# A change to a kernel

A Trainium2 kernel in Tile. Each change is traced through the code before it is run; then its result is given, and at the end why.

## The inputs

From the reference program:

~~~python
D_MODEL = 1024
BATCH = 1
SEQ = 256
DEPTH = 1
DEC_BATCH = 1
DEC_SEQ = 512
PAST_LEN = 128
MIX_WIDTH = D_MODEL
ATTN_WIDTH = MIX_WIDTH // 2
HEAD_DIM = 64
N_HEADS = ATTN_WIDTH // HEAD_DIM
N_KV_HEADS = 2
KV_GROUP = N_HEADS // N_KV_HEADS
KV_WIDTH = N_KV_HEADS * HEAD_DIM
WINDOW = 128
ATTN_BLOCK = 128
HG_WIDTH = MIX_WIDTH - ATTN_WIDTH
HG_EXPAND = 128
HG_HEADS = HG_WIDTH // HG_EXPAND
HG_DK = HG_EXPAND
HG_DV = HG_WIDTH // HG_HEADS
HG_KDIM = HG_HEADS * HG_DK
HG_CHUNK = 64
D_FF = 2816
ALPHA = (2.0 * DEPTH) ** 0.25
BETA_INIT = (8.0 * DEPTH) ** -0.25
EPS = 1e-5
IN_SIZES = (ATTN_WIDTH, KV_WIDTH, KV_WIDTH, HG_KDIM, HG_KDIM, HG_KDIM, HG_WIDTH, HG_WIDTH)
IN_COLS = ATTN_WIDTH + 2 * KV_WIDTH + 3 * HG_KDIM + 2 * HG_WIDTH
kernel_name = "hymba_swa_hgrn2_macaron_deepnorm_encoder"
_drawn_inputs = setup_inputs
def setup_inputs(seed: int = 0) -> dict:
    key = jax.random.key(seed)
    ks = jax.random.split(key, 16)
    f32 = jnp.float32
    nrm = lambda k, shp, s: jax.random.normal(k, shp, f32) * s
    x_prompt = jax.random.normal(ks[0], (BATCH, SEQ, D_MODEL), f32)
    x_sample = jax.random.normal(ks[1], (DEC_BATCH, DEC_SEQ, D_MODEL), f32)
    ln_g = 1.0 + nrm(ks[2], (DEPTH, 3, D_MODEL), 0.02)
    ln_b = nrm(ks[3], (DEPTH, 3, D_MODEL), 0.02)
    ffn_w13 = nrm(ks[4], (DEPTH, 2, D_MODEL, 2 * D_FF), D_MODEL ** -0.5)
    ffn_w2 = nrm(ks[5], (DEPTH, 2, D_FF, D_MODEL), BETA_INIT * D_FF ** -0.5)
    col_scale = jnp.concatenate([
        jnp.ones((ATTN_WIDTH + KV_WIDTH,), f32),
        jnp.full((KV_WIDTH,), BETA_INIT, f32),
        jnp.ones((3 * HG_KDIM,), f32),
        jnp.full((HG_WIDTH,), BETA_INIT, f32),
        jnp.ones((HG_WIDTH,), f32)])
    w_in = nrm(ks[6], (DEPTH, D_MODEL, IN_COLS), D_MODEL ** -0.5) * col_scale
    attn_sink = nrm(ks[7], (DEPTH, N_HEADS), 0.5)
    attn_norm_g = 1.0 + nrm(ks[8], (DEPTH, ATTN_WIDTH), 0.02)
    hg_lb_fwd = nrm(ks[9], (DEPTH + 1, HG_KDIM), 0.5)
    hg_lb_bwd = nrm(ks[10], (DEPTH + 1, HG_KDIM), 0.5)
    hg_norm_g = 1.0 + nrm(ks[11], (DEPTH, HG_WIDTH), 0.02)
    w_out = nrm(ks[12], (DEPTH, MIX_WIDTH, D_MODEL), BETA_INIT * MIX_WIDTH ** -0.5)
    return {"x_prompt": x_prompt, "x_sample": x_sample, "ln_g": ln_g, "ln_b": ln_b,
            "ffn_w13": ffn_w13, "ffn_w2": ffn_w2, "w_in": w_in, "attn_sink": attn_sink,
            "attn_norm_g": attn_norm_g, "hg_lb_fwd": hg_lb_fwd, "hg_lb_bwd": hg_lb_bwd,
            "hg_norm_g": hg_norm_g, "w_out": w_out}
def setup_inputs(seed=0):
    import zlib
    import numpy as np
    out = dict(_drawn_inputs(seed))
    spreads = {}
    factors = {'attn_sink': 8.0, 'attn_norm_g': 8.0, 'hg_norm_g': 8.0}
    for name, (base, spread) in spreads.items():
        noise = np.random.default_rng([zlib.crc32(name.encode()), seed]).standard_normal(out[name].shape)
        drawn = base * np.exp(spread * noise) if base else spread * noise
        out[name] = __import__('jax').numpy.asarray(drawn.astype(out[name].dtype))
    for name, factor in factors.items():
        out[name] = (out[name] * factor).astype(out[name].dtype)
    return out
~~~

## The kernel

This version passes the check below. Parts that the changes do not touch are left out, as marked.

~~~python
from contextlib import ExitStack
import concourse.bass as bass
import concourse.tile as tile
from concourse import mybir
from concourse._compat import with_exitstack
F32 = mybir.dt.float32
F32R = mybir.dt.float32r
U8 = mybir.dt.uint8
AF = mybir.ActivationFunctionType
ALU = mybir.AluOpType
PSUM = bass.MemoryType.PSUM
P = 128
D = 1024
KT = D // P
D_FF = 2816
NF = D_FF // P
TS = 512
TP = 256
T = TS + TP
NT = T // P
NH = 8
HH = 4
ALPHA = 2.0 ** 0.25
EPS = 1e-5
Q = 32
LEVELS = [1, 2, 4, 8, 16]
SEQ_OF = [(0, 3)] * 4 + [(4, 5)] * 2
def view(t, off, dims):
    return bass.AP(t.tensor, t.offset + off, [list(t.ap[0])] + [list(d) for d in dims])
def keep_order(tc, since):
    last = {}
    for i in tc.nc.cur_bb.bb.instructions[since:]:
        if i.engine in last:
            tc.add_manual_dep(i, last[i.engine], mybir.DependencyInfo(
                mybir.DependencyClass.NoSync, mybir.DependencyReason.DATA), reason="keep_order")
        last[i.engine] = i.name
@with_exitstack
def encoder_layer(ctx: ExitStack, tc: tile.TileContext, a, y_prompt, y_sample):
    nc = tc.nc
    pe, act, dve, pool, sp = nc.tensor, nc.scalar, nc.vector, nc.gpsimd, nc.sync
    cst = ctx.enter_context(tc.tile_pool(name="cst", bufs=1))
    wp = ctx.enter_context(tc.tile_pool(name="wp", bufs=1))
    bp = ctx.enter_context(tc.tile_pool(name="bp", bufs=1))
    st = ctx.enter_context(tc.tile_pool(name="st", bufs=2))
    psA = ctx.enter_context(tc.tile_pool(name="psA", bufs=4, space=PSUM))
    psD = ctx.enter_context(tc.tile_pool(name="psD", bufs=2, space=PSUM))
    psT = ctx.enter_context(tc.tile_pool(name="psT", bufs=1, space=PSUM))
    dram = ctx.enter_context(tc.tile_pool(name="dram", bufs=1, space=bass.MemoryType.DRAM))
    x_rows = [a["x_sample"][0, t * P:(t + 1) * P, :] for t in range(4)] + \
# ... lines 50 to 52 left out
    xr = cst.tile([P, NT, D], F32, name="xr")
    ident = cst.tile([P, P], F32, name="ident")
    park = dram.tile([NT, P, D], F32, name="park")
    areaA = cst.tile([P, 3 * 4096], F32R, name="areaA")
    B = {}
    def area_b(n, dt):
        size = 3 * 2048 if n == 1 else 3 * 1024
        B[n] = cst.tile([P, size], dt, name=f"areaB{n}", tag=f"areaB{n}")
    BUFS = {"Kt": (1536, 2), "Ut": (1536, 2), "kc": (1024, 2), "Xt": (1152, 1), "P2": (1024, 1),
            "Dt": (768, 1), "P1": (768, 1), "Ft": (1536, 1), "qt": (768, 1), "nr": (384, 1), "Dc": (192, 1)}
    def buf(tag, dt=F32, n=None):
        size, count = BUFS[tag]
        t_ = bp.tile([P, size], dt, name=tag, tag=tag, bufs=count)
        return t_ if n is None else t_[:, :n]
    def halves(tag, dt=F32):
        return buf(tag, dt).rearrange("p (a b) -> p a b", a=2)
    def xT(t, hl, k, n=1):
        return view(areaA, (t % 3) * 4096 + (t // 3) * 2048 + hl * 1024 + k * P, [[1, n * P]])
    def tri(off, n=P):
        return view(areaA, off, [[4096, 3], [1, n]])
    def spot(b):
        return (areaA, b * 1024, 4096) if b < 4 else (B[1], (b - 4) * 1024, 2048) if b < 6 else (B[2], 0, 1024)
    mhalf = cst.tile([P, 6], F32, name="mhalf")
    dve.memset(mhalf, -0.5)
    def psd(name):
        return psD.tile([P, 512], F32, name=name, tag="pd")
    def pst(name, which):
        return psT.tile([P, 512], F32, name=name, tag=f"pt{which}")
    def psa(name):
        return psA.tile([P, 512], F32, name=name, tag="pa")
    def split(dst_hi, dst_lo, src):
        act.copy(dst_hi, src)
        dve.tensor_tensor(dst_lo, src, dst_hi.bitcast(F32), ALU.subtract)
    def ring():
        return wp.tile([P, 1024], F32R, name="ring", tag="ring", bufs=6)
    def block():
        return wp.tile([P, 512], F32, name="block", tag="block", bufs=BLOCKS)
    def halves_of(*srcs):
# ... lines 91 to 103 left out
        return out
    def unit(*srcs, hl=None):
        raws = halves_of(*srcs)
        hl = hl or (ring(), ring())
        for n, raw in enumerate(raws):
            split(hl[0][:, n * 512:(n + 1) * 512], hl[1][:, n * 512:(n + 1) * 512], raw)
        return hl
    def col_unit(w, c0, n=P, k0=0, kn=KT):
        return w[k0 * P:(k0 + kn) * P, c0:c0 + n].rearrange("(k p) c -> p k c", p=P)
    PASSES = ((0, 0), (0, 1), (1, 0))
    CHUNK = 8
    BLOCKS = 15
    def proj_fm_n(hls, pos):
        pos += [[] for _ in hls]
        for g in range(2):
# ... lines 119 to 129 left out
    def run(gen):
        for _ in gen:
            pass
    def proj_fm(hl):
        pos = []
        run(proj_fm_n([hl], pos))
        return pos[0]
    def each(dst, pos, op):
        for g in range(2):
            op(dst[:, g * 384:(g + 1) * 384], pos[g])
    def split_neg(dst_hi, dst_lo, src):
        act.mul(dst_hi, src, -1.0)
        dve.scalar_tensor_tensor(dst_lo, src, -1.0, dst_hi.bitcast(F32), ALU.mult, ALU.subtract)
    def turned(src, hi, lo, which, split=split):
        pt = pst("ptr", which) if which < 2 else psd("ptr")
        for k in range(4):
            pe.transpose(pt[:, k * P:(k + 1) * P], src[:, k * P:(k + 1) * P], ident)
        split(hi, lo, pt)
    def transposed(t):
        for half in range(2):
            turned(xr[:, t, half * 512:half * 512 + 512], xT(t, 0, half * 4, 4), xT(t, 1, half * 4, 4), half)
        act.mul(xr[:, t, :], xr[:, t, :], ALPHA)
    def constants_loads():
        rows = block()[:24, :P]
        sp.dma_start(rows[0:4, :], a["attn_norm_g"][0].rearrange("(j p) -> j p", p=P))
        sp.dma_start(rows[4:8, :], a["hg_norm_g"][0].rearrange("(j p) -> j p", p=P))
        sp.dma_start(rows[8:16, :], a["hg_lb_fwd"].rearrange("l (j p) -> (l j) p", p=P))
        sp.dma_start(rows[16:24, :], a["hg_lb_bwd"].rearrange("l (j p) -> (l j) p", p=P))
        mraw = block()
        sp.dma_start(mraw[:, :len(LEVELS) * Q], a["c_masks"])
        sink = cst.tile([P, NH], F32, name="sink")
        sk = a["attn_sink"][0]
        sp.dma_start(sink, bass.AP(sk.tensor, sk.offset, [[0, P], [1, NH]]))
        qsc = cst.tile([P, 4], F32, name="qsc")
        sp.dma_start(qsc, a["c_qscale"])
        return rows, mraw, sink, qsc
    def constants(rows, mraw, sink, qsc):
        k = {}
        pc = pst("pc", 0)
        pe.transpose(pc[:, :24], rows, ident[:24, :24])
        colc = cst.tile([P, 24], F32, name="colc")
        act.copy(colc, pc[:, :24])
        lbr = colc[:, 8:24].rearrange("p (d l j) -> p d l j", d=2, l=2)
        lbm = cst.tile([P, 2, HH], F32, name="lbm")
        dve.tensor_tensor(lbm, lbr[:, :, 0, :], lbr[:, :, 1, :], ALU.max)
        lbe = cst.tile([P, 2, 2, HH], F32, name="lbe")
        for l in range(2):
            dve.tensor_tensor(lbe[:, l], lbr[:, :, l, :], lbm, ALU.subtract)
        act.activation(lbe, lbe, AF.Exp)
        lbs = cst.tile([P, 2, HH], F32, name="lbs")
        dve.tensor_tensor(lbs, lbe[:, 0], lbe[:, 1], ALU.add)
        dve.reciprocal(lbs, lbs)
        lb = cst.tile([P, 2, HH], F32, name="lb")
        dve.tensor_tensor(lb, lbe[:, 0], lbs, ALU.mult)
        oml = cst.tile([P, 2, HH], F32, name="oml")
        dve.tensor_scalar(oml, lb, -1.0, 1.0, ALU.mult, ALU.add)
        noml = cst.tile([P, 2, HH], F32, name="noml")
        dve.tensor_scalar(noml, oml, -1.0, None, ALU.mult)
        masks = cst.tile([P, len(LEVELS), Q], U8, name="masks")
        dve.tensor_copy(masks.rearrange("p l c -> p (l c)"), mraw[:, :len(LEVELS) * Q])
        k.update(colc=colc, lb=lb, oml=oml, noml=noml, sink=sink, masks=masks, qsc=qsc)
        return k
    B11, B21, T2, T1, T3, B22, T4 = range(7)
    def blk(b, i):
        tl, off, dist = spot(b)
        return [view(tl, i * dist + off + hl * 512, [[1, 512]]) for hl in range(2)]
    def form(b, src, i, which, split=split):
        turned(src, *blk(b, i), which, split)
    def form_base(b, i, which):
        n, m = {B11: (0, 0), B21: (0, 512), T4: (3, 0), B22: (3, 512)}[b]
        form(b, xr[:, i + n, m:m + 512], i, which)
    def form_sums():
        pieces = [t_[:, n * 512:(n + 1) * 512] for t_ in (buf("Kt"), buf("Kt")) for n in range(3)]
        def parts(i):
            x, y = xr[:, i, :], xr[:, i + 3, :]
            return pieces[2 * i], pieces[2 * i + 1], x[:, :512], x[:, 512:], y[:, :512], y[:, 512:]
        def t1(i):
            u, v, b11, b21, b12, b22 = parts(i)
            dve.tensor_tensor(u, b11, b12, ALU.subtract)
            form(T1, u, i, 0)
        def t2(i):
            u, v, b11, b21, b12, b22 = parts(i)
            dve.scalar_tensor_tensor(v, u, -1.0, b22, ALU.mult, ALU.subtract)
            form(T2, v, i, 2)
            pool.tensor_tensor(v, b21, v, ALU.add)
        def t3(i):
            u, v, b11, b21, b12, b22 = parts(i)
            dve.tensor_tensor(u, b22, b12, ALU.subtract)
            form(T3, u, i, 2)
        def t4(i):
            form(T4, parts(i)[1], i, 2, split_neg)
        return [lambda f=f: [f(i) for i in range(3)] for f in (t1, t2, t3, t4)]
    def scale_residual(t):
        act.mul(xr[:, t, :], xr[:, t, :], ALPHA)
    def ln_sums():
        return st.tile([P, 16], F32, name="ln")
    def ln_stats(t, w, junk=None):
        x = [xr[:, t, c * 512:(c + 1) * 512] for c in range(2)]
        nm, ve, rs = [w[:, 13 + n:14 + n] for n in range(3)]
        if junk:
            dve.tensor_scalar(nm, w[:, 0:1], w[:, 1:2], -1.0 / D, ALU.add, ALU.mult)
            for c in range(2):
                act.activation(junk[c], x[c], AF.Square, bias=nm, accum_out=w[:, 2 + c:3 + c])
            pool.tensor_scalar(ve, w[:, 2:3], w[:, 3:4], 1.0 / D, ALU.add, ALU.mult)
            pool.tensor_scalar(ve, ve, EPS, None, ALU.add)
        else:
            bs = w[:, :12].rearrange("p (a b) -> p a b", a=2)
            for c in range(2):
                dve.bn_stats(bs[:, c, :], x[c])
            dve.bn_aggr(w[:, 13:15], bs)
            dve.tensor_scalar(ve, ve, EPS, None, ALU.add)
            dve.tensor_scalar(nm, nm, -1.0, None, ALU.mult)
        pool.tensor_tensor(rs, ve, mhalf[:, 0:1], ALU.pow)
        return nm, rs
    def ln_apply(t, stats, rows, n=D):
        for s_, r_, o0, o1 in ((stats[0], rows[0], ALU.add, ALU.mult), (stats[1], rows[1], ALU.mult, ALU.add)):
            for c in range(0, D, n):
                x = xr[:, t, c:c + n]
                dve.scalar_tensor_tensor(x, x, s_, r_[:, c:c + n], o0, o1)
    def ln_rows(i, place):
        out = []
        for n in "gb":
            t_ = place()
            row = a["ln_" + n][0, i, :]
            sp.dma_start(t_, bass.AP(row.tensor, row.offset, [[0, P], [1, D]]))
            out.append(t_)
        return out
    PRODUCTS = (B11, T1, T2, B21, T3, B22, T4)
    PAIR = dict(S1=-10, more=-7, A11=-5, A12=-3, A22=1)
    PAIR.update({T1: -4, B11: -2, T2: -1, B21: 0, T3: 1, B22: 2, T4: 4})
    UNIT = dict(S1=-10, more=-7, A11=-8, A12=5, A22=1)
    UNIT.update({T1: -4, B11: -5, T2: 0, T3: 2, T4: 4, B22: 6, B21: 8})
    plans = {}
    def at(slot, phase, f):
        plans.setdefault((slot, phase), []).append(f)
    def play(slot, *phases):
        for phase in phases:
            for f in plans.pop((slot, phase), ()):
                f()
    def plan_form(base, when, blocks, place):
        A11, A12, A21, A22 = blocks
        raw, out = {}, [None] * 7
        def load(n, src):
            raw[n] = block()
            sp.dma_start(raw[n], src)
        def high(b, n):
            rg = place(b)
            out[b] = rg[:, :512], rg[:, 512:1024]
            act.copy(out[b][0], raw[n])
        def low(b, n, more):
            dve.tensor_tensor(out[b][1], raw[n], out[b][0].bitcast(F32), ALU.subtract)
            if more is not None:
                add(n, more)
        def add(n, src):
            pool.dma_start(raw[n], src, accum_op=ALU.add)
        for n, src in (("S1", A22), ("A11", A11), ("A12", A12), ("A22", A22)):
            at(base + when[n], "load", lambda n=n, src=src: load(n, src))
        at(base + when["more"], "load", lambda: add("S1", A21))
        for b, n, more in ((T1, "S1", A11), (T2, "S1", A12), (B22, "S1", None), (B11, "A11", A21),
                           (T3, "A11", None), (B21, "A12", None), (T4, "A22", None)):
            at(base + when[b], "high", lambda b=b, n=n: high(b, n))
            at(base + when[b], "low", lambda b=b, n=n, more=more: low(b, n, more))
        return out
    def pair_blocks(idx, j):
        w = a["w13_t"][idx, j].rearrange("p b k c -> p b (k c)")
        A22, A11, A12, A21 = [w[:, b] for b in range(4)]
        return A11, A12, A21, A22
    def first_loads(idx, j):
        A11, A12, A21, A22 = pair_blocks(idx, j)
        out = []
        for src in (A11, A22, A12, A22, A21):
            t_ = block()
            sp.dma_start(t_, src)
            out.append(t_)
        pool.dma_start(out[1], A21, accum_op=ALU.add)
        return out
    def first_form(loaded, place):
        X, S1, A12, A22, R = loaded
        out = [None] * 7
        def put(n, src):
            rg = place(n)
            out[n] = rg[:, :512], rg[:, 512:1024]
            split(*out[n], src)
        def plus(n, dst, x, y):
            def f():
                dve.tensor_tensor(dst, x, y, ALU.add)
                put(n, dst)
            return f
        return {B11: lambda: put(B11, X), B21: lambda: put(B21, A12), T3: plus(T3, R, X, R),
                T2: plus(T2, X, R, A22), T1: lambda: put(T1, S1), B22: plus(B22, X, X, A12),
                T4: lambda: put(T4, A22)}, out
    def pair_products(ws, C, before, after, then):
        Ab, Cb, Bb = psa("pa")[:, :384], psa("pa")[:, :384], pst("pb", 0)[:, :384]
        s1, us = buf("nr"), buf("qt")
# ... lines 324 to 348 left out
    CONST = {}
    BLOCK = ((1, 2), (3, 0))
    FILLS = (1, 2) * 7
    W2R = ("kc", "kc", "P2", "Xt")
    ORD = (1, 2, 0, 2, 1, 0, 2, 0, 2, 0, 2)
    def ffn(idx, ln_idx, tail, first):
        w2 = a["ffn_w2"][0, idx]
        hT = {}
        def gate_pair(ws, before, after):
            G = halves("Ut")
            pair_products(ws, [G[:, 0, :384], G[:, 0, 384:], G[:, 1, 384:]], before, after, {
                T3: lambda: act.activation(G[:, 1, 384:], G[:, 1, 384:], AF.Silu, scale=-1.0),
                B22: lambda: act.activation(G[:, 0, :], G[:, 0, :], AF.Silu),
                T4: lambda C21: act.activation(G[:, 1, :384], C21, AF.Silu, scale=-1.0)})
            return G
        def up_pair(ws, G, H, before, after):
            def times(j, n, sign, src=None):
                c = slice(n * 384, (n + 1) * 384)
                if sign > 0:
                    dve.tensor_tensor(H[:, j, c], H[:, j, c], G[:, j, c], ALU.mult)
                else:
                    dve.scalar_tensor_tensor(H[:, j, c], H[:, j, c] if src is None else src, -1.0, G[:, j, c],
                                             ALU.mult, ALU.mult)
            pair_products(ws, [H[:, 0, :384], H[:, 0, 384:], H[:, 1, 384:]], before, after, {
                B21: lambda: times(0, 0, 1), T3: lambda: times(1, 1, -1), B22: lambda: times(0, 1, 1),
                T4: lambda C21: times(1, 0, -1, C21)})
            return H
        def plan_hidden(base, G, H, hs, sums, late=0):
            out = {}
            def base_block(b, j, n, when):
                c = slice(n * 384, (n + 1) * 384)
                out[b] = hi, lo = hs[j][:, c], hs[j][:, T + n * 384:T + (n + 1) * 384]
                at(base + when, "high", lambda: act.copy(hi, H[:, j, c]))
                at(base + when, "form", lambda: dve.tensor_tensor(lo, H[:, j, c], hi.bitcast(F32), ALU.subtract))
# ... lines 383 to 388 left out
            t2, t4 = G[:, 1, 384:], G[:, 1, :384]
            def low(b, src):
                dve.tensor_tensor(out[b][1], src, out[b][0].bitcast(F32), ALU.subtract)
            at(base + 13 + late, "form", lambda: dve.tensor_tensor(
# ... lines 393 to 395 left out
            at(base + 14 + late, "form", lambda: dve.scalar_tensor_tensor(t2, G[:, 0, :384], -1.0, H[:, 1, 384:],
                                                                  ALU.mult, ALU.subtract))
            at(base + 15 + late, "high", lambda: act.copy(out[T2][0], t2))
            at(base + 15 + late, "form", lambda: low(T2, t2))
            at(base + 15 + late, "form", lambda: dve.scalar_tensor_tensor(t4, t2, -1.0, H[:, 1, :384],
                                                                  ALU.mult, ALU.subtract))
            at(base + 16 + late, "high", lambda: act.copy(out[T4][0], t4))
            at(base + 16 + late, "form", lambda: dve.tensor_tensor(ft[:, T:], G[:, 0, :], ft[:, :T].bitcast(F32),
                                                            ALU.subtract))
            at(base + 17, "form", lambda: low(T4, t4))
            return out
        def unit_blocks(s):
            r = [[w2[f * P:(f + 1) * P, c * 512:(c + 1) * 512] for f in (2 * s, 2 * s + 1)] for c in range(2)]
            return r[0][0], r[0][1], r[1][0], r[1][1]
        W2AT = {B11: "kc", T2: "kc", T3: "P2", T4: "kc", B21: "P2", T1: "Xt", B22: "kc"}
        C11, C12, C21, C22 = (0, 0, 0.5), (0, 1, 0.5), (1, 0, -0.5), (1, 1, -0.5)
        CHAINS = ([(B11, [C11]), (T2, [C12]), (T3, [C22]), (T4, [C21])],
                  [(T1, [C22]), (B22, [C12])], [(B21, [C11])])
        SEQUENCE = [(c, n, i) for c, chain in enumerate(CHAINS) for n in range(len(chain)) for i in range(3)]
        def form_groups(h, ws):
            banks = {}
            def group(c, n, i):
                b, outs = CHAINS[c][n]
                if n == 0:
                    banks[c, i] = psd("pd") if i < 2 else pst("pd", 1)
                pd = banks[c, i]
                for m, (hi, wi) in enumerate(PASSES):
                    pe.matmul(pd, lhsT=h[b][hi][:, i * P:(i + 1) * P], rhs=ws[b][wi],
                              start=n == 0 and m == 0, stop=m == 2, skip_group_check=True)
                for half, tok, sign in outs:
                    xs = xr[:, tok * 3 + i, half * 512:(half + 1) * 512]
                    dve.scalar_tensor_tensor(xs, pd, sign, xs, ALU.mult, ALU.add)
            return [lambda x=x: group(*x) for x in SEQUENCE]
        def w2_units(s, last=False, base=None):
            out = [[], []]
            for c in range(2):
                for j in range(2):
                    raws = []
                    def load(c=c, j=j, raws=raws):
                        raws.append(block())
                        f = 2 * s + j
                        sp.dma_start(raws[0], w2[f * P:(f + 1) * P, c * 512:(c + 1) * 512])
                    def high(c=c, j=j, raws=raws):
                        rg = buf(W2R[c * 2 + j], F32R, 1024) if not last else \
                            view(B[2], c * 1024, [[1, 1024]]) if j else view(B[1], 3072 + c * 1024, [[1, 1024]])
                        out[c].append((rg[:, :512], rg[:, 512:]))
                        act.copy(rg[:, :512], raws[0])
                    def low(c=c, j=j, raws=raws):
                        hi, lo = out[c][j]
                        dve.tensor_tensor(lo, raws[0], hi.bitcast(F32), ALU.subtract)
                    n = base + 4 * c + 2 * j
                    at(base if last else n, "load", load)
                    at(n + 3, "high", high)
                    at(n + 3, "low", low)
            return out
        def group(fs, hl, t, c, total=None):
            pd = psd("pd")
            n, tot = 0, 3 * len(fs)
            for f, w in zip(fs, hl):
                for hi, wi in PASSES:
                    pe.matmul(pd, lhsT=hT[f][:, hi * T + t * P:hi * T + (t + 1) * P], rhs=w[wi],
                              start=n == 0, stop=n == tot - 1)
                    n += 1
            xs = xr[:, t, c * 512:(c + 1) * 512]
            dve.scalar_tensor_tensor(xs, pd, 0.5, xs, ALU.mult, ALU.add, accum_out=total)
        NS = NF // 2
        def first_weights(loaded):
            places = {B11: "kc", T1: "Xt", T2: "kc", B21: "P2"}
            return first_form(loaded, lambda b: buf(places[b], F32R, 1024) if b in places else ring())
        def first_pairs(start):
            G = halves("Ut")
            hl = []
            def plain(n, blocks):
                for m in range(2):
# ... lines 470 to 496 left out
            for f in (do[B11], do[T1], sums[0], do[T3], do[T2], sums[1], do[B21], sums[2], do[B22], sums[3],
                      do[T4]):
                f()
            return G, ws
        since = len(nc.cur_bb.bb.instructions)
        if idx == 0:
            G, up = first()
            pairs = {}
        else:
            G, ws = first_pairs(first)
            pairs = {1: ws}
            since = len(nc.cur_bb.bb.instructions)
        units, groups = {}, []
        hs = [buf("Kt", F32R) for _ in range(2)]
        ft, dt, p1 = [buf(n, F32R) for n in ("Ft", "Dt", "P1")]
        for s in range(1, NS):
            for n in range(2):
                pairs[2 * s + n] = plan_form(14 * s + 7 * n, PAIR, pair_blocks(idx, n * NS + s), lambda b: ring())
            if s < NS - 1:
                units[s - 1] = plan_form(14 * s, UNIT, unit_blocks(s - 1), lambda b: buf(W2AT[b], F32R, 1024))
        hl = [w2_units(NS - 2, False, 14 * NS - 14), w2_units(NS - 1, True, 14 * NS - 3)]
        END = 14 * NS
        def before(slot):
            play(slot, "load", "low", "form")
        def after(slot):
            play(slot + 1, "high")
            if slot >= END - 14:
                return
            for _ in range(FILLS[slot % 14]):
                if groups:
                    groups.pop(0)()
        for slot in sorted({slot for slot, phase in plans if phase == "load" and slot < 7}):
            play(slot, "load")
        for s in range(NS):
            base = 14 * s
            if s:
                if s < NS - 1:
                    groups += form_groups(hidden, units[s - 1])
                G = gate_pair(pairs[2 * s], lambda k: before(base + k), lambda k: after(base + k))
            else:
                if idx == 0:
                    raws = []
                    at(12, "load", lambda: raws.extend(constants_loads()))
                    at(20, "form", lambda: CONST.update(constants(*raws)))
                else:
                    for t in range(NT):
                        at(8 + t, "form", lambda t=t: scale_residual(t))
            H = halves("Ut")
            if s < NS - 2:
                hidden = plan_hidden(base, G, H, hs, (ft, dt, p1), s == idx == 0)
            elif s == NS - 2:
                for j in range(2):
                    at(END - 14 + j, "high", lambda j=j, H=H: act.copy(hs[j][:, :T], H[:, j, :]))
                    at(END - 14 + j, "form", lambda j=j, H=H: dve.tensor_tensor(
                        hs[j][:, T:], H[:, j, :], hs[j][:, :T].bitcast(F32), ALU.subtract))
                hT[2 * s], hT[2 * s + 1] = hs
            if s == idx == 0:
                up(H, before, after)
                continue
            up_pair(pairs[2 * s + 1], G, H, lambda k: before(base + 7 + k), lambda k: after(base + 7 + k))
        keep_order(tc, since)
        for j in range(2):
            hT[NF - 2 + j] = hj = view(B[1], j * 2 * T, [[1, 2 * T]])
            split(hj[:, :T], hj[:, T:], H[:, j, :])
        for slot in range(END, END + 20):
            play(slot, "load", "high", "low")
        assert not plans and not groups
        bc = ln_rows(ln_idx, lambda: buf("Ut", n=1024))
        stats = {}
        def finish(t):
            ln_apply(t, stats[t], bc, 512 if t == NT - 1 else D)
            tail(t)
        for t in range(NT):
            w = ln_sums()
            last = t == NT - 1
            for c in range(2):
                group(range(NF - 4, NF), hl[0][c] + hl[1][c], t, c, None if last else w[:, c:c + 1])
            stats[t] = ln_stats(t, w, None if last else [buf("Ft", n=512)] * 2)
            if t > 0:
                finish(t - 1)
        finish(NT - 1)
    def first_a():
        w = ln_sums()
        act.activation(w[:, :1], mhalf[:, :1], AF.Silu)
        area_b(1, F32R)
        area_b(2, F32R)
        rw = [xr[:, n, :].rearrange("p (m k c) -> p m k c", m=2, k=4) for n in range(2)]
        G = halves("Ut")
        xb = [buf(n) for n in ("Kt", "Kt", "Ft", "Ut")]
        x3 = [t_.rearrange("p (k c) -> p k c", k=4) for t_ in xb]
        PLACE = (B11, B21, T4, B22)
        wu = [[block() for m in range(2)] for h in range(2)]
        def load_w(q, m):
            sp.dma_start(rw[q][:, m], a["w13_t"][0, 0][:, BLOCK[m][q]])
        def load_x(q, k0, k1):
            sp.dma_start(x3[q][:, k0:k1], a["x_t"][q // 2, q % 2][:, k0:k1])
        load_w(0, 0)
        load_x(0, 0, 1)
# ... lines 595 to 607 left out
        sp.dma_start(ident, a["c_ident"])
        def piece(b, hl, k0, k1):
            tl, off, dist = spot(b)
            return view(tl, off + hl * 512 + k0 * P, [[P, k1 - k0], [dist, 3], [1, P]])
        def high(b, q, k0, k1):
            act.copy(piece(b, 0, k0, k1), x3[q][:, k0:k1].rearrange("p k (i c) -> p k i c", i=3))
        def low(b, q, k0, k1):
            dve.tensor_tensor(piece(b, 1, k0, k1), x3[q][:, k0:k1].rearrange("p k (i c) -> p k i c", i=3),
                              piece(b, 0, k0, k1).bitcast(F32), ALU.subtract)
        wq = [[ring().rearrange("p (m k c) -> p m k c", m=2, k=4) for _ in range(2)] for _ in range(2)]
        def split_w(q, m, k0, k1):
            hi, lo = [t_[:, m, k0:k1] for t_ in wq[q]]
            split(hi, lo, rw[q][:, m, k0:k1])
        def multiply(bank, hi, lo, b, k, first, last):
            tl, off, dist = spot(b)
            for i, (wt, xi) in enumerate(((hi, 0), (hi, 1), (lo, 0))):
                pe.matmul(bank, lhsT=wt[:, k * P:(k + 1) * P],
                          rhs=view(tl, off + xi * 512 + k * P, [[dist, 3], [1, P]]),
                          start=first and i == 0, stop=last and i == 2)
        def gate(banks, q, k0, k1):
            for k in range(k0, k1):
                for m in range(2):
                    hi, lo = [t_[:, m].rearrange("p k c -> p (k c)") for t_ in wq[q % 2]]
                    multiply(banks[m], hi, lo, PLACE[q], k, q % 2 == 0 and k == 0, q % 2 == 1 and k == 3)
        def put_x(q, k0, k1):
            high(PLACE[q], q, k0, k1)
            low(PLACE[q], q, k0, k1)
        def silu(banks, n):
            for m in range(2):
                act.activation(G[:, m, n * 384:(n + 1) * 384], banks[m], AF.Silu)
# ... lines 638 to 665 left out
        def high_w(h, m):
            rg = ring() if h == 0 else buf(("P2", "kc")[m], F32R, 1024)
            hls[h][m] = rg[:, :512], rg[:, 512:1024]
            act.copy(rg[:, :512], wu[h][m])
        def low_w(h, m):
            dve.tensor_tensor(hls[h][m][1], wu[h][m], hls[h][m][0].bitcast(F32), ALU.subtract)
        def both(f, b, q):
            for k0 in (0, 2):
                f(b, q, k0, k0 + 2)
        for f in (high_w, low_w):
            for m in range(2):
                f(0, m)
        dve.tensor_tensor(b11, b11, b12, ALU.subtract)
        dve.tensor_tensor(b12, b22, b12, ALU.subtract)
        dve.scalar_tensor_tensor(b22, b11, -1.0, b22, ALU.mult, ALU.subtract)
        silu(late, 1)
        for m in range(2):
            high_w(1, m)
        at(6, "form", lambda: [low_w(1, m) for m in range(2)])
        at(6, "form", lambda: dve.scalar_tensor_tensor(b21, b22, -1.0, b21, ALU.mult, ALU.subtract))
        for b, q, slot in ((T2, 3, 7), (T1, 0, 8), (T3, 2, 10), (T4, 1, 12)):
            at(slot, "high", lambda b=b, q=q: both(high, b, q))
            at(slot, "form", lambda b=b, q=q: both(low, b, q))
        for t in range(NT):
            at(6 + t, "load", lambda t=t: sp.dma_start(xr[:, t, :], x_rows[t]))
            at(10 + t, "form", lambda t=t: scale_residual(t))
        def up(H, before, after):
            for n in range(2):
                banks = [psa("pa")[:, :384] for _ in range(2)]
                for h in range(2):
                    for m in range(2):
                        slot = 6 + 4 * n + 2 * h + m
                        before(slot)
                        for k in range(4):
                            multiply(banks[m], *hls[h][m], PLACE[2 * n + h], k, h == 0 and k == 0, h == 1 and k == 3)
                        if h:
                            c = slice(n * 384, (n + 1) * 384)
                            dve.tensor_tensor(H[:, m, c], banks[m], G[:, m, c], ALU.mult)
                        after(slot)
        return G, up
    def tail_mix(t):
        transposed(t)
        sp.dma_start(park[t], xr[:, t, :])
    ffn(0, 0, tail_mix, first_a)
    w_in = a["w_in"][0]
    w_out = a["w_out"][0]
    QO, KO, VO, QH, FF, FB, IH, GH = 0, 512, 640, 768, 1280, 1792, 2304, 2816
    TILES = ((0, 4), (4, 2))
# ... lines 714 to 724 left out
    ORDER = ["f0", "b0", "q0", "k", "a0", "a1", "a2", "a3", "v", "i00", "i01", "i10", "i11", "f1", "b1", "q1",
             "f2", "b2", "q2", "f3", "b3", "q3", "g00", "g01", "g10", "g11"]
    units = {}
    def take(name, ahead=2):
        for n in ORDER[:ORDER.index(name) + 1 + ahead]:
            if n not in units:
                units[n] = unit(*srcs[n])
        return units[name]
    colc, lb, oml, noml, sink, masks, qsc = [CONST[n] for n in
                                             ("colc", "lb", "oml", "noml", "sink", "masks", "qsc")]
    ssq = cst.tile([P, HH, NT], F32, name="ssq")
    orr = cst.tile([P, HH, NT], F32, name="orr")
# ... lines 737 to 750 left out
    def hgrn_gates(h, pf, pb, state):
        Ft = halves("Ft")
        Kt = halves("Kt")
        state["F"], state["K"] = Ft, Kt
        for d, p_ in ((1, pf), (0, pb)):
            s = Kt[:, 1 - d, :]
            li = 1 - d
            each(s, p_, lambda d, p: act.activation(d, p, AF.Sigmoid))
            dve.tensor_scalar(Ft[:, d, :], s, oml[:, li, h:h + 1], lb[:, li, h:h + 1], ALU.mult, ALU.add)
            dve.tensor_scalar(s, s, 1.0, noml[:, li, h:h + 1], ALU.subtract, ALU.mult)
    def hgrn_scores(h, pq, state):
        Ft, Kt = state["F"], state["K"]
# ... lines 763 to 774 left out
        def quads(pb, key, query, w=Q):
            for t in range(NT):
                for j in range(P // w):
                    pe.matmul(pb[j * w:(j + 1) * w, t * w:(t + 1) * w], lhsT=key(t, j), rhs=query(t, j),
                              start=True, stop=True)
        def at(tile_, side, t, c, w=Q):
            return view(tile_, side * T + t * P + c * w, [[1, w]])
# ... lines 782 to 866 left out
    def values(c):
        return proj_tm(f"i{c}", lambda t, p: act.copy(xr[:, t, c * 256:(c + 1) * 256], p))
    hs = [{} for _ in range(HH)]
    def hgrn_head(h):
        pos = []
        if h == 0:
            yield from proj_fm_n([take("f0", 1), take("b0")], pos)
        else:
            yield from proj_fm_n([take(f"f{h}")], pos)
            yield from proj_fm_n([take(f"b{h}")], pos2 := [])
            pos += pos2
        hgrn_gates(h, *pos, hs[h])
        yield from proj_fm_n([take(f"q{h}")], pq := [])
        yield from hgrn_scores(h, pq[0], hs[h])
# ... lines 881 to 883 left out
    if True:
        negrel = buf("nr")
        sp.dma_start(negrel, a["c_negrel"])
        QT = [halves(n, F32R) for n in ("Kt", "Ut", "Kt", "Ut")]
        KK = [[view(B[2], (2 * n + hl) * T, [[1, T]]) for hl in range(2)] for n in range(2)]
        Ls = [view(B[1], j * 1536, [[384, 4], [1, 384]]) for j in range(2)]
        V = view(B[1], 4 * T, [[P, NT], [1, P]])
        PTs = [view(B[1], 5 * T + j * 384, [[1, 384]]) for j in range(2)]
        vT = view(B[1], 6 * T, [[1, T]])
        rows = [slice(0, 64), slice(64, 128)]
# ... lines 894 to 918 left out
        def attend(t, kv):
# ... lines 920 to 925 left out
            mx = st.tile([P, 4], F32, name="mx")
            nm = st.tile([P, 4], F32, name="nm")
            es = st.tile([P, 4], F32, name="es")
            den = st.tile([P, 4], F32, name="den")
            L = Ls[kv]
            pp = {}
            def logits(j):
                h = h0 + j
                ps = psd("ps")
                for hl in range(2):
                    pe.matmul(ps[:, :nk * P], lhsT=QT[j][:, kv, t * P:(t + 1) * P],
                              rhs=KK[kv][hl][:, kb0 * P:(kb1 + 1) * P], start=hl == 0, stop=hl == 1)
                dve.tensor_tensor_reduce(
                    out=L[:, j, :nk * P], in0=ps[:, :nk * P], in1=negrel[:, ro:ro + nk * P],
                    scale=2.0 ** -(h + 1), scalar=sink[:, h:h + 1], op0=ALU.add, op1=ALU.max,
                    accum_out=mx[:, j:j + 1])
            def turn(j):
                pp[j] = pst("pp", j % 2)
                for i in range(nk):
                    pe.transpose(pp[j][:, i * P:(i + 1) * P], L[:, j, i * P:(i + 1) * P], ident)
                (dve.tensor_copy if j % 2 else act.copy)(PTs[j % 2][:, :nk * P], pp[j][:, :nk * P])
            def outputs(j):
                h = h0 + j
                for i in range(nk):
                    pe.matmul(pp[j][:, 384:448], lhsT=PTs[j % 2][:, i * P:(i + 1) * P],
                              rhs=V[:, kb0 + i, kv * 64:kv * 64 + 64], start=i == 0, stop=i == nk - 1)
                act.mul(o[:, h * 64:(h + 1) * 64], pp[j][:, 384:448], den[:, j:j + 1])
# ... lines 953 to 973 left out
            if kv:
                ss = st.tile([P, 1], F32, name="ss")
                act.activation(L[:, 0:2, :256], o.rearrange("p (a b) -> p a b", a=2), AF.Square, accum_out=ss)
                sv = st.tile([P, 1], F32, name="sv")
                dve.tensor_scalar(sv, ss, 1.0 / 512, EPS, ALU.mult, ALU.add)
                rs = st.tile([P, 1], F32, name="ars")
                pool.tensor_tensor(rs, sv, mhalf[:, 0:1], ALU.pow)
                dve.tensor_scalar(o, o, rs, None, ALU.mult)
        def background():
            yield from values(0)
            hgrn_out(0, hs[0])
            yield
            yield from values(1)
            yield from hgrn_head(1)
            hgrn_out(1, hs[1])
        back = background()
        def step(gen):
            return next(gen, back) is not back
# ... lines 992 to 1000 left out
    def cat_in(hi, lo, src, g):
        act.mul(hi, src, g)
        dve.scalar_tensor_tensor(lo, src, g, hi.bitcast(F32), ALU.mult, ALU.subtract)
    area_b(1, F32R)
    area_b(2, F32)
    catA, gates_ = B[1], B[2]
    def cat(t, hl, k):
        if k >= 4:
            return xT(t, hl, k)
        return view(catA, (t % 3) * 2048 + (t // 3) * 1024 + hl * 512 + k * P, [[1, P]])
    def gate(t, c0, n):
        return view(gates_, (t % 3) * 1024 + (t // 3) * 512 + c0, [[1, n]])
# ... lines 1013 to 1020 left out
    def gates(c):
        def evac(t, p):
            sg = buf("kc", n=256)
            act.activation(sg, p, AF.Sigmoid)
            dve.tensor_tensor(gate(t, c * 256, 256), sg, p, ALU.mult)
        return proj_tm(f"g{c}", evac)
# ... lines 1027 to 1029 left out
    def out_unit(k, *places):
        raws = halves_of(w_out[k * P:(k + 1) * P, :])
        if not isinstance(places[0], list):
            places = [[p_[:, c * 512:(c + 1) * 512] for c in range(2)] for p_ in places]
        for c in range(2):
            split(places[0][c], places[1][c], raws[c])
        return places
# ... lines 1037 to 1048 left out
    def out_part(t, po, ks):
        for c in range(2):
            for k in ks:
                for n, (xi, wi) in enumerate(PASSES):
                    pe.matmul(po[c], lhsT=cat(t, xi, k), rhs=wo[k][wi][c],
                              start=k == 0 and n == 0, stop=k == KT - 1 and n == 2)
    pos = {}
    order = range(NT)
    for t in order[:2]:
        pos[t] = [psa("pwo") for _ in range(2)]
# ... lines 1059 to 1070 left out
    for t in order:
        sp.dma_start(xr[:, t, :], park[t])
    bc = ln_rows(1, lambda: buf("kc"))
    stats = {}
    def finish(t):
        ln_apply(t, stats[t], bc)
        if t < 3:
            form_base(B11, t, 0)
            form_base(B21, t, 1)
        else:
            form_base(T4, t - 3, 0)
    for t in order:
        if t not in pos:
            pos[t] = [psa("pwo") for _ in range(2)]
            out_part(t, pos[t], range(4))
        out_part(t, pos[t], range(4, 8))
        w = ln_sums()
        last = t == NT - 1
        for c in range(2):
            xs = xr[:, t, c * 512:(c + 1) * 512]
            dve.scalar_tensor_tensor(xs, pos[t][c], 1.0, xs, ALU.mult, ALU.add,
                                     accum_out=None if last else w[:, c:c + 1])
        stats[t] = ln_stats(t, w, None if last else pos[t])
        if t > 0:
            finish(t - 1)
    finish(NT - 1)
    area_b(1, F32R)
    def start_b(b):
        if b == B22:
            for i in range(3):
                form_base(b, i, (1, 2, 1)[i])
    def tail_out(t):
        n = 512 if t == NT - 1 else D
        for c in range(0, D, n):
            sp.dma_start(y_rows[t][:, c:c + n], xr[:, t, c:c + n])
    ffn(1, 2, tail_out, start_b)
_INS = ["x_prompt", "x_sample", "ln_g", "ln_b", "ffn_w13", "ffn_w2", "w_in", "attn_sink",
        "attn_norm_g", "hg_lb_fwd", "hg_lb_bwd", "hg_norm_g", "w_out"]
def _constants():
    import numpy as np
    i = np.arange(P)
    c = {"c_ident": np.eye(P, dtype=np.float32)}
    rel = np.arange(384)[None, :] - P - i[:, None]
    c["c_negrel"] = np.where(np.abs(rel) <= P, -np.abs(rel), -1e30).astype(np.float32)
    j = np.arange(Q)
# ... lines 1116 to 1122 left out
def _layouts(arrays):
    import numpy as np
    x = np.concatenate([arrays["x_sample"][0], arrays["x_prompt"][0]], axis=0)
    xt = x.reshape(2, T // 2, 2, 4, P).transpose(0, 2, 4, 3, 1)
    w = arrays["ffn_w13"][0].reshape(2, 2, 4, P, NF, 2, P).transpose(0, 4, 3, 5, 1, 2, 6)
    w = w.reshape(2, NF, P, 4, 4, P)[:, :, :, [3, 0, 1, 2]]
    return {"x_t": np.ascontiguousarray(xt), "w13_t": np.ascontiguousarray(w)}
def kernel(**inputs):
# ... lines 1131 to 1138 left out
    aps = {n: nc.dram_tensor(n, v.shape, mybir.dt.from_np(v.dtype), kind="ExternalInput").ap()
           for n, v in arrays.items()}
    y_p = nc.dram_tensor("y_prompt", (1, TP, D), F32, kind="ExternalOutput").ap()
    y_s = nc.dram_tensor("y_sample", (1, TS, D), F32, kind="ExternalOutput").ap()
# ... lines 1143 to 1147 left out
~~~

## The check

Each version is built for the chip and then run in the instruction-level simulator with its race detector on. The run must end, and the outputs must be finite and agree with the reference within bounds. A version can fail by a data race, a semaphore race, a deadlock, NaN or inf, wrong values, a read of memory that it has not written, or a refusal by the build. The simulator fills memory that was never written with NaN and refuses most reads of bytes that still belong to an earlier tile. Tile gives a tile its slot at its first write; tiles of one tag take their slots in the order in which the code first writes them, while other ready work may be reordered; a deadlock over slots is found when the kernel is built.

## Change 1, to the kernel above

~~~diff
--- before.py
+++ after.py
@@ -223,29 +223,50 @@
         act.mul(xr[:, t, :], xr[:, t, :], ALPHA)
     def ln_sums():
         return st.tile([P, 16], F32, name="ln")
+    def ln_mean(w):
+        nm = w[:, 13:14]
+        dve.tensor_scalar(nm, w[:, 0:1], w[:, 1:2], -1.0 / D, ALU.add, ALU.mult)
+        return nm
+    def ln_squares(t, w, junk):
+        for c in range(2):
+            act.activation(junk[c], xr[:, t, c * 512:(c + 1) * 512], AF.Square, bias=w[:, 13:14],
+                           accum_out=w[:, 2 + c:3 + c])
+    def ln_power(w):
+        pool.tensor_tensor(w[:, 15:16], w[:, 14:15], mhalf[:, 0:1], ALU.pow)
+        return w[:, 15:16]
+    def ln_scale(w):
+        ve = w[:, 14:15]
+        dve.tensor_scalar(ve, w[:, 2:3], w[:, 3:4], 1.0 / D, ALU.add, ALU.mult)
+        dve.tensor_scalar(ve, ve, EPS, None, ALU.add)
+        return ln_power(w)
+    def ln_bn(t, w, c):
+        dve.bn_stats(w[:, 6 * c:6 * c + 6], xr[:, t, c * 512:(c + 1) * 512])
+    def ln_bn_end(w):
+        nm, ve = w[:, 13:14], w[:, 14:15]
+        dve.bn_aggr(w[:, 13:15], w[:, :12].rearrange("p (a b) -> p a b", a=2))
+        dve.tensor_scalar(ve, ve, EPS, None, ALU.add)
+        rs = ln_power(w)
+        dve.tensor_scalar(nm, nm, -1.0, None, ALU.mult)
+        return nm, rs
     def ln_stats(t, w, junk=None):
-        x = [xr[:, t, c * 512:(c + 1) * 512] for c in range(2)]
-        nm, ve, rs = [w[:, 13 + n:14 + n] for n in range(3)]
         if junk:
-            dve.tensor_scalar(nm, w[:, 0:1], w[:, 1:2], -1.0 / D, ALU.add, ALU.mult)
-            for c in range(2):
-                act.activation(junk[c], x[c], AF.Square, bias=nm, accum_out=w[:, 2 + c:3 + c])
-            pool.tensor_scalar(ve, w[:, 2:3], w[:, 3:4], 1.0 / D, ALU.add, ALU.mult)
-            pool.tensor_scalar(ve, ve, EPS, None, ALU.add)
-        else:
-            bs = w[:, :12].rearrange("p (a b) -> p a b", a=2)
-            for c in range(2):
-                dve.bn_stats(bs[:, c, :], x[c])
-            dve.bn_aggr(w[:, 13:15], bs)
-            dve.tensor_scalar(ve, ve, EPS, None, ALU.add)
-            dve.tensor_scalar(nm, nm, -1.0, None, ALU.mult)
-        pool.tensor_tensor(rs, ve, mhalf[:, 0:1], ALU.pow)
-        return nm, rs
+            nm = ln_mean(w)
+            ln_squares(t, w, junk)
+            return nm, ln_scale(w)
+        for c in range(2):
+            ln_bn(t, w, c)
+        return ln_bn_end(w)
+    def ln_first(t, nm, g, mid, n=D):
+        for c in range(0, D, n):
+            k = slice(c, c + n)
+            dve.scalar_tensor_tensor(mid[:, k], xr[:, t, k], nm, g[:, k], ALU.add, ALU.mult)
+    def ln_second(t, rs, b, mid, n=D):
+        for c in range(0, D, n):
+            k = slice(c, c + n)
+            dve.scalar_tensor_tensor(xr[:, t, k], mid[:, k], rs, b[:, k], ALU.mult, ALU.add)
     def ln_apply(t, stats, rows, n=D):
-        for s_, r_, o0, o1 in ((stats[0], rows[0], ALU.add, ALU.mult), (stats[1], rows[1], ALU.mult, ALU.add)):
-            for c in range(0, D, n):
-                x = xr[:, t, c:c + n]
-                dve.scalar_tensor_tensor(x, x, s_, r_[:, c:c + n], o0, o1)
+        ln_first(t, stats[0], rows[0], xr[:, t, :], n)
+        ln_second(t, stats[1], rows[1], xr[:, t, :], n)
     def ln_rows(i, place):
         out = []
         for n in "gb":
@@ -436,17 +457,16 @@
                         f = 2 * s + j
                         sp.dma_start(raws[0], w2[f * P:(f + 1) * P, c * 512:(c + 1) * 512])
                     def high(c=c, j=j, raws=raws):
-                        rg = buf(W2R[c * 2 + j], F32R, 1024) if not last else \
-                            view(B[2], c * 1024, [[1, 1024]]) if j else view(B[1], 3072 + c * 1024, [[1, 1024]])
+                        rg = ring() if last else buf(W2R[c * 2 + j], F32R, 1024)
                         out[c].append((rg[:, :512], rg[:, 512:]))
                         act.copy(rg[:, :512], raws[0])
                     def low(c=c, j=j, raws=raws):
                         hi, lo = out[c][j]
                         dve.tensor_tensor(lo, raws[0], hi.bitcast(F32), ALU.subtract)
-                    n = base + 4 * c + 2 * j
-                    at(base if last else n, "load", load)
-                    at(n + 3, "high", high)
-                    at(n + 3, "low", low)
+                    n = base + (8 + c if last else 4 * c + 2 * j + 3)
+                    at(base + 2 * c + j if last else n - 3, "load", load)
+                    at(n, "high", high)
+                    at(n, "low", low)
             return out
         def group(fs, hl, t, c, total=None):
             pd = psd("pd")
@@ -514,7 +534,7 @@
                 pairs[2 * s + n] = plan_form(14 * s + 7 * n, PAIR, pair_blocks(idx, n * NS + s), lambda b: ring())
             if s < NS - 1:
                 units[s - 1] = plan_form(14 * s, UNIT, unit_blocks(s - 1), lambda b: buf(W2AT[b], F32R, 1024))
-        hl = [w2_units(NS - 2, False, 14 * NS - 14), w2_units(NS - 1, True, 14 * NS - 3)]
+        hl = [w2_units(NS - 2, False, 14 * NS - 14), w2_units(NS - 1, True, 14 * NS - 10)]
         END = 14 * NS
         def before(slot):
             play(slot, "load", "low", "form")
@@ -536,8 +556,8 @@
             else:
                 if idx == 0:
                     raws = []
-                    at(12, "load", lambda: raws.extend(constants_loads()))
-                    at(20, "form", lambda: CONST.update(constants(*raws)))
+                    at(27, "load", lambda: raws.extend(constants_loads()))
+                    at(34, "form", lambda: CONST.update(constants(*raws)))
                 else:
                     for t in range(NT):
                         at(8 + t, "form", lambda t=t: scale_residual(t))
@@ -550,31 +570,53 @@
                     at(END - 14 + j, "form", lambda j=j, H=H: dve.tensor_tensor(
                         hs[j][:, T:], H[:, j, :], hs[j][:, :T].bitcast(F32), ALU.subtract))
                 hT[2 * s], hT[2 * s + 1] = hs
+            else:
+                for j in range(2):
+                    hT[NF - 2 + j] = view(B[1], j * 2 * T, [[1, 2 * T]])
+                for j, n0, n1, slot in ((0, 0, 2, END - 1), (1, 1, 2, END - 1), (1, 0, 1, END)):
+                    c, c2 = slice(n0 * 384, n1 * 384), slice(T + n0 * 384, T + n1 * 384)
+                    hj = hT[NF - 2 + j]
+                    at(slot, "high", lambda hj=hj, c=c, j=j, H=H: act.copy(hj[:, c], H[:, j, c]))
+                    at(slot, "form", lambda hj=hj, c=c, c2=c2, j=j, H=H: dve.tensor_tensor(
+                        hj[:, c2], H[:, j, c], hj[:, c].bitcast(F32), ALU.subtract))
             if s == idx == 0:
                 up(H, before, after)
                 continue
             up_pair(pairs[2 * s + 1], G, H, lambda k: before(base + 7 + k), lambda k: after(base + 7 + k))
-        keep_order(tc, since)
-        for j in range(2):
-            hT[NF - 2 + j] = hj = view(B[1], j * 2 * T, [[1, 2 * T]])
-            split(hj[:, :T], hj[:, T:], H[:, j, :])
         for slot in range(END, END + 20):
-            play(slot, "load", "high", "low")
+            play(slot, "load", "low", "form")
         assert not plans and not groups
         bc = ln_rows(ln_idx, lambda: buf("Ut", n=1024))
-        stats = {}
-        def finish(t):
-            ln_apply(t, stats[t], bc, 512 if t == NT - 1 else D)
-            tail(t)
+        ws, nms, rss, mids = {}, {}, {}, {}
+        def first_half(t, n=D):
+            mids[t] = buf("Ft", n=D)
+            ln_first(t, nms[t], bc[0], mids[t], n)
+        def second_half(t, n=D):
+            ln_second(t, rss[t], bc[1], mids[t], n)
         for t in range(NT):
-            w = ln_sums()
+            w = ws[t] = ln_sums()
             last = t == NT - 1
+            if t:
+                rss[t - 1] = ln_scale(ws[t - 1])
             for c in range(2):
                 group(range(NF - 4, NF), hl[0][c] + hl[1][c], t, c, None if last else w[:, c:c + 1])
-            stats[t] = ln_stats(t, w, None if last else [buf("Ft", n=512)] * 2)
-            if t > 0:
-                finish(t - 1)
-        finish(NT - 1)
+                if last:
+                    ln_bn(t, w, c)
+                if c == 0 and t:
+                    second_half(t - 1)
+            if last:
+                nms[t], rss[t] = ln_bn_end(w)
+                first_half(t, 512)
+                tail(t - 1)
+                second_half(t, 512)
+                tail(t)
+            else:
+                nms[t] = ln_mean(w)
+                first_half(t)
+                ln_squares(t, w, [psa("junk")] * 2)
+                if t:
+                    tail(t - 1)
+        keep_order(tc, since)
     def first_a():
         w = ln_sums()
         act.activation(w[:, :1], mhalf[:, :1], AF.Silu)
@@ -687,8 +729,8 @@
             at(slot, "high", lambda b=b, q=q: both(high, b, q))
             at(slot, "form", lambda b=b, q=q: both(low, b, q))
         for t in range(NT):
-            at(6 + t, "load", lambda t=t: sp.dma_start(xr[:, t, :], x_rows[t]))
-            at(10 + t, "form", lambda t=t: scale_residual(t))
+            at(8 + t, "load", lambda t=t: sp.dma_start(xr[:, t, :], x_rows[t]))
+            at(12 + t, "form", lambda t=t: scale_residual(t))
         def up(H, before, after):
             for n in range(2):
                 banks = [psa("pa")[:, :384] for _ in range(2)]
@@ -1090,7 +1132,7 @@
             xs = xr[:, t, c * 512:(c + 1) * 512]
             dve.scalar_tensor_tensor(xs, pos[t][c], 1.0, xs, ALU.mult, ALU.add,
                                      accum_out=None if last else w[:, c:c + 1])
-        stats[t] = ln_stats(t, w, None if last else pos[t])
+        stats[t] = ln_stats(t, w, None if last else [buf("Ft", n=512)] * 2)
         if t > 0:
             finish(t - 1)
     finish(NT - 1)
~~~

### Trace

1. The hunks in order.
- `ln_stats` and `ln_apply` are cut into `ln_mean`, `ln_squares`, `ln_power`, `ln_scale`, `ln_bn`, `ln_bn_end`, `ln_first` and `ln_second`. They use columns 0-15 of the `ln` tile (2 slots). Two pool ops move to DVE.
- `w2_units(last)` writes into `ring()` (6 slots) instead of views of `B[1]` and `B[2]`. Its slots change and its base goes from 151 to 144.
- Constants move from slots 12/20 to 27/34.
- The splits of the last pair into `hT[20]` and `hT[21]` (in `B[1]`) become planned pieces at `END - 1` and `END`.
- The final loop plays "load", "low", "form". `keep_order` moves to the end of `ffn`.
- The LN loop is pipelined: `mids` in `Ft` (1 slot), junk in `psa` (4 slots).
- In `first_a`, the `xr` loads go to 8+t and the scaling to 12+t.
- The mixer LN's junk goes from `pos[t]` to `Ft`.

2. LN arithmetic. `ln_mean` puts -(sum)/D in column 13. `ln_squares` uses it as bias and accumulates into columns 2 and 3. `ln_scale` adds them, divides by D, adds EPS in column 14, and the pool power lands in column 15. `ln_first` gives (x+nm)*g and `ln_second` gives mid*rs+b, which is the old pair of ops. In `ln_bn_end` the pool reads column 14 while DVE negates column 13, so the bytes are disjoint. The DVE operands are [P,1] SBUF fp32 slices, legal as tensor and as pointer scalar.

3. LN pipeline, by hand.
- t=0: group c0 and c1 write `w0` columns 0 and 1; then mean, `first_half(0)` into Ft, and squares into junk.
- t=1: `ln_scale(ws[0])`, group c0 (first write of `w1`), `second_half(0)` reads mid0 and writes `xr[0]`, group c1, mean, `first_half(1)` (new Ft), squares, `tail(0)`.
- t=5: `ln_scale(ws[4])`, group c0, `ln_bn` c0, `second_half(4)`, group c1, `ln_bn` c1, end, `first_half(5)`, `tail(4)`, `second_half(5)`, `tail(5)`.

Is `rss` read before it is written? `rss[t-1]` is set at the top of trip t, and `rss[5]` by `ln_bn_end`. Does `second_half` overwrite `xr` before the squares read it? `ln_squares(t)` is written a trip earlier, so that is a tracked WAR.

4. Slots under `keep_order`. Each engine now follows written order through the LN, so it is enough that a tile is finished with, in program order, before the next claim on its slot.
- `Ft`: mid(t) is claimed after `second_half(t-1)`. The older `ft` serves groups that end before slot 140, since `after` returns at `slot >= END - 14` and the assert demands `groups` be empty.
- `ln`: `w(t)` needs `w(t-2)` free; its last reader is `second_half(t-2)` in trip t-1, earlier.
- `pa` junk: five tiles, each ending with its own two ACT writes.
- `Ut`: the two `bc` rows need G and H; H's last reader is the `END` form, played before `ln_rows`.
- `pt0`/`pt1` in `transposed`: each is emptied by its own split.

No claim precedes its release, so no cycle appears.

5. Rings at the end. Pair 21 has base 147. Its highs come at 143 (T1), 145, 146, 147, 148, 149 and 151 (T4), and its products at 147 (B11) to 153 (T4). A high of slot n is played in `after(n-1)`. At `after(151)` only B22 and T4 are still needed, and two new rings make 4. At `after(152)` T4 plus four makes 5, within 6. Lows at 152 and 153 follow their highs. After the FFN, two rings are free for the first `take`, and the other four free after the t=5 groups.

6. Blocks. The last w2 raws load at 144-147 and are read until 153. Near 147 pair 21 holds up to three or four, the NS-2 unit two or three, and these four: about 11 of 15.

7. Are highs lost, since the final loop no longer plays them? Slots 153 and 154 are played by `after(152)` and `after(153)`. The `hl[0]` highs are at 143, 145, 147, 149. Nothing lies beyond 154, so the assert holds.

8. `hT` in `B[1]`. The pieces cover elements 0-3071, where T3 and B22 activation blocks lie (`spot(4)`, `spot(5)`). T3's product is slot 151 and B22's is 152; the first write is in `after(152)`. T4 reads `B[2]`. Tile orders the write behind those reads.

Is H final there? `up_pair` finishes H[0,0] at B21, H[1,1] at T3, H[0,1] at B22 and H[1,0] at T4. The `END - 1` pieces take the first three and the `END` piece takes the fourth. This needs the `then` callback of product k to run before `after(k)`; the body of `pair_products` is left out and cannot settle it. The printed `up` of `first_a` evacuates before `after(slot)`, and the split of pieces matches that order. Every column range is covered once: j=0 768, j=1 384+384, with lows offset by T.

9. Constants. Slot 34 is 28+6, the last product of a gate pair, as slot 20 was 14+6. So `pst("pc", 0)` meets `Bb` (same tag `pt0`) at the same place in a pair. Two blocks are held from 27 to 34; near slot 32 about 10 of 15 are live. `CONST` is read only after `ffn(0)`.

10. `first_a` rows. Load t at 8+t, scale at 12+t: rows 0-5 are scaled at 12-17. Groups start in `after(14)`: xr0 at 14, xr1 and xr2 at 15 (scaled at 13 and 14), xr3 at 18 (scaled at 15), xr4 and xr5 at 19 (scaled at 16, 17). Each scale precedes its first accumulation. The later loads only relax the wait on the weights kept in `xr[0]` and `xr[1]`.

11. Junk. The FFN junk is fp32 in one PSUM bank written by ACT; the Trainium skill's PSUM page lets ScalarE write 4-byte dtypes. Nobody reads it. The mixer's `Ft` junk is a tile per trip, written by two activations and then free; the HGRN tiles under that tag belong to heads already written out, though `hgrn_out` is left out.

12. Weighing. No printed line shows a missing writer, a lost phase or an unreleasable slot. The riskiest access is the early copy of H[0,1] and H[1,0] into `hT`; the printed callbacks `B22: lambda: times(0, 1, 1)` and `T4` match the chosen slots, with only the callback-before-`after` order unseen. The next risk is a slot cycle from the extended `keep_order`, closed by `second_half(t - 1)` standing before `first_half(t)`. The forecast is a pass; the main alternative would be wrong values.

Verdict before the run: it passes the check (chance of passing: 80 in 100).

### Result

The version passed the check. It also gave the right result on a Trainium2 chip.

## Why change 1 passed

A near version deadlocked:

~~~text
DeadlockException: Deadlock detected!
Tile block_1440 (needed by I-1441, InstDMACopy from kernel.py::295) is waiting for a slot of tag 'block' (without tag= or offset=, a tile's tag is its name) of pool 'wp' (bufs=15); all of that tag's slots are held by block_1044, block_1105, block_1131, block_1208, block_1210, block_1325, block_1327, block_1360, block_1412, block_1414, block_1416, block_976, block_978, block_980, block_985.
Tile pc_1167 (needed by I-1168, InstMatmult from kernel.py::169) is waiting for a slot of tag 'pt0' of pool 'psT' (bufs=1); all of that tag's slots are held by pb_1073.
[cut]
~~~

From that version to this one:

~~~diff
--- before.py
+++ after.py
@@ -557,6 +557,6 @@
                 if idx == 0:
                     raws = []
-                    at(32, "load", lambda: raws.extend(constants_loads()))
-                    at(38, "form", lambda: CONST.update(constants(*raws)))
+                    at(27, "load", lambda: raws.extend(constants_loads()))
+                    at(34, "form", lambda: CONST.update(constants(*raws)))
                 else:
                     for t in range(NT):
~~~

The easiest break is the moved constants set-up. `constants` claims `pst("pc", 0)`, which is tag `pt0` with one slot. `pair_products` claims that same slot per pair through `pst("pb", 0)`. `keep_order` pins each engine to written order, so a `pc` transpose written while `Bb` is still needed by later instructions on its engines waits for a slot whose release stands behind it.

The passing line is `at(34, "form", lambda: CONST.update(constants(*raws)))`. Slot 34 is 28+6, the last product of a gate pair, as the earlier slot 20 was 14+6. The near version used 38, which is 35+3, the fourth of seven products. Its message names the result: `pc_1167`, needed by I-1168, waits for `pt0`, held by `pb_1073`.

The `block` line, with all 15 slots held while I-1441 waits, is likely a consequence: readers queued behind the stuck transpose do not free their blocks. The load slot (32 against 27) is likely not the cause. The rest of the message is cut.

The rule, that a one-slot tile must not still be needed by later instructions on the claiming engine, comes from the message and from `keep_order`. The body of `pair_products` is left out, so the release of `Bb` by slot 34 is shown by the pass.

The trace in hindsight. Step 9 decided it: slot 34 equals 28+6, where `pc` "meets `Bb` (same tag `pt0`) at the same place in a pair". It leaned on the old slot 20 and did not show the release of `Bb`, and step 12 ranked other accesses as riskier.

Step 10 is false at "xr3 at 18" and "xr4 and xr5 at 19". `FILLS` pops 1, 2, 1, 2, so the T2 groups first reach xr3 in `after(16)` and xr4, xr5 in `after(17)`. Scaling at 15, 16 and 17 still precedes them.

Step 6 is false at "about 11 of 15": near 147 it is 3+2+4 = 9.

Step 8 rested on the left-out callback order and step 11 on `hgrn_out`; the pass settles both for the simulator's run.

To carry over. When work claiming a one-slot PSUM tag moves to another slot of a schedule pinned by `keep_order`, reduce old and new slots to positions within the pair and check that the tag's other tile is finished there.
